# A change to a kernel

A Trainium2 kernel in raw Bass. Each change is traced through the code before it is run; then its result is given, and at the end why.

## The inputs

From the reference program:

~~~python
D_MODEL = 1024
BATCH = 1
SEQ = 256
DEPTH = 2
N_META = 16
BLOCK = 128
N_A_LAYERS = DEPTH // 2
N_B_LAYERS = DEPTH - N_A_LAYERS
CONV_WIDTH = 31
N_HEADS = 8
HEAD_DIM = D_MODEL // (2 * N_HEADS)
V_DIM = 2 * HEAD_DIM
ROT_DIM = HEAD_DIM // 4
ROPE_THETA = 500000.0
PEER_HEADS = 8
PEER_KEYS = 128
PEER_EXPERTS = PEER_KEYS * PEER_KEYS
PEER_HALF = 128
PEER_QDIM = 2 * PEER_HALF
PEER_TOPK = 16
PEER_CHUNK = 128
EPS = 1e-6
N_MIXERS = 3
HEAD_DIM_2 = 64
N_HEADS_2 = D_MODEL // HEAD_DIM_2
D_FF = 4 * D_MODEL
ROPE_THETA_2 = 10000.0
NORM_EPS = 1e-6
NEG_INF = -1e30
NSA_KV_GROUPS = 4
NSA_CMP_LEN = 32
NSA_CMP_STRIDE = 16
NSA_CMP_HIDDEN = 4 * HEAD_DIM_2
NSA_SEL_LEN = 64
NSA_TOP_N = 16
NSA_WINDOW = 512
NSA_SEL_QBLOCK = 32
NSA_FORCE_BONUS = 1000.0
FOX_QBLOCK = 128
SWA_KV_HEADS = 2
SWA_WINDOW = 128
BAND_QBLOCK = 128
N_LAYERS_A = len(range(0, DEPTH, N_MIXERS))
N_LAYERS_B = len(range(1, DEPTH, N_MIXERS))
N_LAYERS_C = len(range(2, DEPTH, N_MIXERS))
def setup_inputs(seed=0):
    out = dict(first_inputs(seed))
    for name, value in second_inputs(seed + 1).items():
        if name != "x":
            out[name + "_2"] = value
    return out
def setup_inputs(seed=0):
    import zlib
    import numpy as np
    out = dict(_drawn_inputs(seed))
    spreads = {}
    factors = {'a_norm_g': 8.0,
     'a_pw1_b': 3.706,
     'a_ln_g': 5.103,
     'a_ln_b': 3.687,
     'kv_norm_g': 6.938,
     'b_norm_g': 8.0,
     'b_lambda_k2': 3.258,
     'b_subln_g': 7.771,
     'f_norm_g': 8.0,
     'f_wq': 3.143,
     'f_subkey1': 3.248,
     'f_subkey2': 3.227,
     'f_u': 3.524,
     'f_v': 3.118,
     'final_norm_g': 5.728}
    for name, (base, spread) in spreads.items():
        noise = np.random.default_rng([zlib.crc32(name.encode()), seed]).standard_normal(out[name].shape)
        drawn = base * np.exp(spread * noise) if base else spread * noise
        out[name] = jnp.asarray(drawn.astype(out[name].dtype))
    for name, factor in factors.items():
        out[name] = (out[name] * factor).astype(out[name].dtype)
    return out
~~~

## The kernel

This version passes the check below. Parts that the changes do not touch are left out, as marked.

~~~python
from contextlib import ExitStack
import numpy as np
import concourse.bass as bass
from concourse import mybir
F32 = mybir.dt.float32
F32R = mybir.dt.float32r
U32 = mybir.dt.uint32
I32 = mybir.dt.int32
ALU = mybir.AluOpType
ACT = mybir.ActivationFunctionType
AX_X = mybir.AxisListType.X
P = 128
D = 1024
NC = D // P
META = 16
SEQ = 256
T0 = META + SEQ
NT = SEQ // P
CONV_W = 31
EPS = 1e-6
HEADS = 8
TOPK = 16
KEYS = 128
# ... lines 24 to 31 left out
NCMP = (SEQ - CMP_L) // CMP_STEP + 1
GROUPS = 4
SCALE = 0.125
ARENA = SEQ * KEYS
META_PICKS = 16
META_DOT, META_GELU, META_ADD = 5, 40, 44
CAND_ROWS = [(0, 1, 16), (1, 1, 8), (2, 1, 5), (3, 1, 4), (4, 1, 3), (5, 3, 2), (8, 8, 1)]
NCAND = sum(na * nb for _, na, nb in CAND_ROWS)
# ... lines 40 to 45 left out
    _at += NC * _n
NVEC = _at
CONST_A = [("ident", P), ("ones", P), ("iota", P), ("meta_sum", META)]
# ... lines 49 to 57 stand in the diff
    ("conv_taps", dict()),
    ("layernorm", dict()),
# ... lines 60 to 66 stand in the diff
    ("norm", dict(gain="b_norm_g", gi=0, tokens=SEQ)),
    ("q_proj", dict(chunks=8)),
    ("diff_attn", dict()),
    ("subln", dict()),
    ("turn_out", dict()),
# ... lines 72 to 78 stand in the diff
    ("nsa_proj", dict(chunks=20)),
    ("nsa_compress", dict(chunks=8)),
    ("nsa_attn", dict()),
    ("turn_out", dict()),
    ("proj_keep", dict(chunks=8)),
    ("norm", dict(gain="norm_g_2", gi=1, tokens=SEQ, into="add")),
    ("norm", dict(gain="norm_g_2", gi=2, tokens=SEQ)),
    ("dense", dict(chunks=2 * FFC, what="mlp", tokens=SEQ, n=FFC, early=0, layer=0)),
    ("norm", dict(gain="norm_g_2", gi=3, tokens=SEQ, into="add")),
# ... lines 88 to 100 left out
    for at, (kind, q) in enumerate(STAGES):
# ... lines 102 to 113 left out
            peer_tiles += len(peer_token_tiles(q["tokens"]))
# ... lines 115 to 119 left out
def peer_token_tiles(tokens):
    return [(META + P * i, P) for i in range(NT)] + ([(0, META)] if tokens > SEQ else [])
def build_program(nc, dram, spill, meta_dram, out):
    stages = lay_out_stages()
    with ExitStack() as ctx:
        def sb(name, shape, dt=F32):
            return ctx.enter_context(nc.sbuf_tensor(name, shape, dt))
        def sem(name):
            return ctx.enter_context(nc.semaphore(name))
        h = sb("h", [P, NC, T0])
        x_hi = sb("x_hi", [P, NC, T0], F32R)
        x_lo = sb("x_lo", [P, NC, T0], F32R)
        ring = sb("ring", [P, CHUNK_SLOTS, D])
        vecs = sb("vecs", [P, NVEC])
        const_a = sb("const_a", [P, sum(n for _, n in CONST_A)])
        w_hi = sb("w_hi", [P, SPLITS, HALF], F32R)
        w_lo = sb("w_lo", [P, SPLITS, HALF], F32R)
        gated_hi = sb("gated_hi", [P, 2, SEQ], F32R)
# ... lines 138 to 143 stand in the diff
        meta_small = sb("meta_small", [P, 3, META_PICKS])
        small = sb("small", [P, 96])
        arena = sb("arena", [P, ARENA])
        banks = ctx.enter_context(nc.psum_tensor("banks", [P, 8, 512], F32))
        cols = {}
        at = 0
        for name, n in CONST_A:
            cols[name] = const_a[:, at:at + n]
            at += n
        ident, ones, iota = cols["ident"], cols["ones"], cols["iota"]
        iota_cand = iota[:, 0:NCAND]
        meta_sum = cols["meta_sum"]
        meta_weight, meta_act, meta_coef = meta_small[:, 0], meta_small[:, 1], meta_small[:, 2]
        class Carve:
            def __init__(self, at=0):
                self.at = at
            def __call__(self, *dims, dt=None):
                n = int(np.prod(dims))
                v = arena[:, self.at:self.at + n]
                self.at += n
                assert self.at <= ARENA
                if dt is not None:
                    v = v.bitcast(dt)
                if len(dims) == 2:
                    v = v.rearrange("p (a b) -> p a b", b=dims[1])
                if len(dims) == 3:
                    v = v.rearrange("p (a b c) -> p a b c", b=dims[1], c=dims[2])
                return v
        top = Carve(ARENA - (NC * T0 + 3 * T0))
        squares = top(NC, T0)
        root, rstd, mean = top(T0), top(T0), top(T0)
        cv = Carve()
        glu_u = cv(NC, CONV_W - 1 + T0)
        conv_y = cv(NC, T0)
        conv_odd = cv(NC, T0)
        glu_sig = cv(2, T0)
# ... lines 180 to 205 stand in the diff
        qT = av(NC, SEQ)
        kT = av(NC, T0)
        v_tok = av(3, D)
# ... lines 209 to 212 left out
        o_tok = av(NT, D)
        o_sq = av(NT, D)
# ... lines 215 to 221 left out
        at = cb_at
# ... lines 223 to 229 left out
        at = cc_at
# ... lines 231 to 264 left out
        early_landed = [sem(f"early_landed{j}") for j in range(4)]
        early_summed, early_act_ready = sem("early_summed"), sem("early_act_ready")
        spill_stored = [sem(f"spill_stored{j}") for j in range(4)]
# ... lines 268 to 293 left out
            "mean_summed", "centred", "var_summed", "ln_root_ready", "ln_scaled"))
        raw_ready, rot_ready, cos_ready, rope_done = (sem(n) for n in ("raw_ready", "rot_ready", "cos_ready", "rope_done"))
# ... lines 296 to 303 stand in the diff
        out_turned, out_hi_ready = sem("out_turned"), sem("out_hi_ready")
        sub_squared, sub_root_ready = sem("sub_squared"), sem("sub_root_ready")
# ... lines 306 to 321 left out
        def plus(base, i, per):
            return base if i is None else i * per + base
        def split_hi(act, hn, i=None):
# ... lines 325 to 327 left out
            act.wait_ge(chunk_landed[slot_of(n)], plus(16 * (n // CHUNK_SLOTS + 1), i, 16 * 8 // CHUNK_SLOTS))
            if hn >= SPLITS:
                act.wait_ge(half_used, plus(hn - SPLITS + 1, i, 16))
            act.activation(w_hi[:, hn % SPLITS], raw_half(hn), ACT.Copy).then_inc(hi_ready, 1)
        def split_lo(dve, hn, i=None):
            if hn >= 2 * N_CHUNKS:
                return
            dve.wait_ge(hi_ready, plus(hn + 1, i, 16))
# ... lines 336 to 342 left out
        class Steps:
            def __init__(self, eng, sem_):
                self.eng, self.sem, self.n = eng, sem_, 0
            def mark(self, ins):
                ins.then_inc(self.sem, 1)
                self.n += 1
                return self.n
            def join(self, n=None):
                self.eng.wait_ge(self.sem, self.n if n is None else n)
            def link(self, ins):
                self.mark(ins)
                self.join()
# ... lines 355 to 396 left out
        def block_rows(eng, kv):
            src = (kcT, vcT)[kv]
            dst = blocks[kv].rearrange("p l (g c) -> p l g c", g=GROUPS)
            for g in range(GROUPS):
                rows = slice(64 * (g % 2), 64 * (g % 2) + 64)
                tokens = src[rows, g // 2].rearrange("p (c l f) -> p l f c", l=8, f=2)
                for par in range(2):
                    for half in range(2):
                        ins = eng.tensor_tensor(
# ... lines 406 to 486 left out
        def _(sp):
# ... lines 488 to 540 left out
            def early_stream(s, first):
                e0, early = s["e0"], s["early"]
                def fetch(k, i=None):
                    sp.dma_start(early_ring[:, k % 4], first(plus(k, i, 4))).then_inc(early_landed[k % 4], 16)
                def store(k, i=None):
                    sp.wait_ge(early_act_ready, plus(e0 + k + 1, i, 4))
                    sp.dma_start(spill[bass.ds(plus(k, i, 4), 1), :, 0:s["tokens"]].rearrange("a p n -> (a p) n"),
                                 early_act[:, k % 4, 0:s["tokens"]]).then_inc(spill_stored[k % 4], 16)
# ... lines 549 to 578 left out
        def _(pe):
# ... lines 580 to 617 left out
            def peer_select(s):
                pe.wait_ge(subkeys_landed, 16 * (s["layer"] + 1))
                tiles = peer_token_tiles(s["tokens"])
                e0, tk_ = s["e0"], tok_slice(SEQ)
# ... lines 622 to 625 left out
                def scores(i):
                    t0, n = tiles[i]
                    if s["pt0"] + i:
                        pe.wait_ge(scores_stored, s["pt0"] + i)
                    if t0 == 0:
                        pe.wait_ge(meta_q_ready, 1)
                        for f in range(2):
                            mm = pe.matmul(banks[:, 0, f * KEYS:(f + 1) * KEYS], meta_q[:, f], subkeys[:, f, :],
                                           start=True, stop=True)
                    for m in range(16 if t0 else 0):
# ... lines 636 to 695 stand in the diff
                def up(b, n, freed, i=None):
                    if freed is not None:
                        pe.wait_ge(act_ready, plus(freed, i, 4))
                    project(n, 6 + b, tokens, i)
                def down(b, n, ready, first, last, i=None, per=4):
                    pe.wait_ge(gated_ready, plus(ready, i, per))
                    for half in range(2):
                        pe.wait_ge(lo_ready, plus(2 * n + half + 1, i, 16))
# ... lines 704 to 818 left out
                def turn(u):
                    pe.wait_ge(exp_done, u0 + u + 1)
                    if u >= 1:
                        pe.wait_ge(turned_stored, u0 + u)
                    for (src, kn, bank, col) in units[u]["turns"]:
                        mm = pe.transpose(banks[0:kn, 4 + bank, col:col + P], src, ident)
                    mm.then_inc(turned, 1)
# ... lines 826 to 885 left out
        def _(act):
# ... lines 887 to 900 left out
            def weigh_taps(list_):
                for c, w in list_:
# ... lines 903 to 911 left out
                    else:
                        ins = act.activation(dst, src, ACT.Copy, scale=tap)
# ... lines 914 to 927 left out
            def layernorm(s):
# ... lines 929 to 937 left out
                for c in range(NC):
                    act.activation(x_hi[:, c], squares[:, c], ACT.Copy).then_inc(x_hi_ready, 1)
            def keep(s, dst, tokens):
                for m in range(s["chunks"] if s["kind"] != "fox_proj" else 16):
                    follow(split_hi, act, s["n0"] + m)
                    act.wait_ge(half_used, 2 * (s["n0"] + m + 1))
                    act.activation(dst(m), banks[:, m % 4, 0:tokens], ACT.Copy).then_inc(bank_free, 1)
            def peer_select(s):
                tiles, e0 = peer_token_tiles(s["tokens"]), s["e0"]
                if len(tiles) > NT:
                    act.activation(meta_q.rearrange("p f (h t) -> p f h t", h=HEADS),
                                   peer_q.rearrange("p (h f) t -> p f h t", f=2)[:, :, :, 0:META], ACT.Copy)\
                       .then_inc(meta_q_ready, 1)
                    act.wait_ge(meta_x_turned, 1)
                    act.activation(meta_row[0:META, 0, :].rearrange("p (a n) -> p a n", a=2), banks[0:META, 4:6, :],
                                   ACT.Copy).then_inc(meta_x_ready, 1)
                for i, (t0, n) in enumerate(tiles):
                    act.wait_ge(tile_scores, s["pt0"] + i + 1)
                    if t0:
                        dst, src = tile_scores_sb[i].rearrange("p (a m) k -> p a (m k)", a=4), banks[:, 0:4, :]
                    else:
# ... lines 959 to 1004 stand in the diff
                func = ACT.Gelu if s["what"] == "peer" else ACT.Relu
                def one(b, k, n, freed, i=None):
                    if n > n0 or i is not None:
                        follow(split_hi, act, n, i)
                    act.wait_ge(half_used, plus(2 * n + 2, i, 16))
                    if freed is not None:
                        act.wait_ge(gated_f32_ready, plus(freed, i, 4))
                    act.activation(act_out[:, b, 0:tokens], banks[:, 6 + b, 0:tokens], func).then_inc(act_ready, 1)
                    if n > n0 or i is not None:
                        split_hi(act, 2 * (n + 1) + SPLITS, i)
                    act.wait_ge(gated_f32_ready, plus(d0 + k + 1, i, 4))
                    act.activation(gated_hi[:, b, 0:tokens], act_gated[:, 0:tokens], ACT.Copy).then_inc(gated_hi_ready, 1)
                    if n > n0 or i is not None:
                        split_hi(act, 2 * (n + 1) + 1 + SPLITS, i)
                def early_one(k, i=None):
                    if k >= 2 or i is not None:
                        split_hi(act, 2 * (n0 + k - 2) + SPLITS, i)
                    act.wait_ge(gated_f32_ready, plus(d0 + k + 1, i, 8))
                    if k >= 2 or i is not None:
                        act.wait_ge(half_used, plus(2 * (n0 + k - 1), i, 16))
                    act.activation(gated_hi[:, k % 2, 0:tokens], act_gated[:, 0:tokens], ACT.Copy).then_inc(gated_hi_ready, 1)
# ... lines 1026 to 1083 left out
            def nsa_compress(s):
# ... lines 1085 to 1087 left out
                for kv in range(2):
# ... lines 1089 to 1091 left out
                    ins = act.activation(hid[:, 2 * kv:2 * kv + 2, 0:GROUPS * NCMP],
# ... lines 1093 to 1097 left out
            def attend(s, units):
                u0 = s["u0"]
                def store(u):
                    act.wait_ge(turned, u0 + u + 1)
                    if u >= 2:
                        act.wait_ge(av_done, u0 + u - 1)
                    for rows, bank, width in units[u]["stores"]:
                        ins = act.activation(probsT[0:rows, u % 2, 512 * bank:512 * bank + width],
                                             banks[0:rows, 4 + bank, 0:width], ACT.Copy)
                    ins.then_inc(turned_stored, 1)
                for u in range(len(units) + 1):
                    if u < len(units):
# ... lines 1110 to 1114 left out
                        for mp in units[u]["maps"]:
                            i = mp["i"]
                            ins = act.activation(mp["e"], banks[:, 2 * (u % 2) + mp["bank"], mp["col"]:mp["col"] + mp["nk"]],
# ... lines 1118 to 1176 left out
        def _(dve):
# ... lines 1178 to 1192 left out
            def conv_in(s):
                for p_ in range(8):
# ... lines 1195 to 1199 left out
                    dve.scalar_tensor_tensor(out=glu_u[:, p_, CONV_W - 1:], in0=banks[:, (2 * p_) % 4, 0:T0],
                                             scalar=vec("a_pw1_b", 0, p_), in1=glu_sig[:, p_ % 2],
                                             op0=ALU.add, op1=ALU.mult).then_inc(glu_done, 1)
            def layernorm(s):
                dve.wait_ge(mean_summed, 1)
                steps.link(dve.tensor_scalar(mean[:, :], banks[:, 0, 0:T0], 1.0 / D, None, ALU.mult))
                dve.tensor_tensor(conv_y[:, :, :], conv_y[:, :, :], mean.unsqueeze(1).broadcast_to([P, NC, T0]),
                                  ALU.subtract).then_inc(centred, 1)
                dve.wait_ge(ln_root_ready, 1)
                steps.link(dve.reciprocal(rstd[:, :], root[:, :]))
                for c in range(NC):
                    dve.tensor_tensor(squares[:, c], conv_y[:, c], rstd[:, :], ALU.mult).then_inc(ln_scaled, 1)
            def proj_add(s):
                tk_ = tok_slice(s["tokens"])
                for m in range(8):
# ... lines 1215 to 1217 left out
                    if s["bias"]:
                        ins = dve.scalar_tensor_tensor(out=dst, in0=src, scalar=vec("a_pw2_b", 0, m), in1=dst,
                                                       op0=ALU.add, op1=ALU.add)
                    else:
                        ins = dve.tensor_tensor(dst, src, dst, ALU.add)
                    ins.then_inc(bank_free, 1)
            def top16(n, src, vals, idx, rest, count):
                for m in range(count):
                    steps.mark(dve.max(vals[0:n, m, 0:8], src(m)))
                steps.join()
                for m in range(count):
                    steps.mark(dve.max_index(idx[0:n, m, 0:8], vals[0:n, m, 0:8], src(m)))
                    steps.mark(dve.match_replace(rest[0:n, m], vals[0:n, m, 0:8], src(m), LOWEST))
                steps.join()
                for m in range(count):
                    steps.mark(dve.max(vals[0:n, m, 8:16], rest[0:n, m]))
                steps.join()
                for m in range(count):
                    last = dve.max_index(idx[0:n, m, 8:16], vals[0:n, m, 8:16], rest[0:n, m])
# ... lines 1237 to 1308 stand in the diff
                def meta_step(k):
                    j, later = divmod(k - META_DOT, 2)
                    if k < META_ADD:
# ... lines 1312 to 1328 left out
                    if j == 0:
                        ins = dve.tensor_scalar(meta_x[:, :], meta_row[:, g % 2], meta_coef[:, 0:1], None, ALU.mult)
                    else:
                        dve.wait_ge(meta_row_used, g)
                        ins = dve.scalar_tensor_tensor(out=meta_x[:, :], in0=meta_row[:, g % 2], scalar=meta_coef[:, j:j + 1],
                                                       in1=meta_x[:, :], op0=ALU.mult, op1=ALU.add)
                    ins.then_inc(meta_added if j == META_PICKS - 1 else meta_row_used, 1)
                def gate(b, step):
                    a, o = act_out[:, b, 0:tokens], act_gated[:, 0:tokens]
                    g = spread[:, 0:tokens, bass.ds(step, 1)].rearrange("p t k -> p (t k)") if s["what"] == "peer" else a
                    dve.tensor_tensor(o, a, g, ALU.mult).then_inc(gated_f32_ready, 1)
                def gated_rest(b):
                    dve.tensor_tensor(gated_lo[:, b, 0:tokens], act_gated[:, 0:tokens], gated_hi[:, b, 0:tokens].bitcast(F32),
                                      ALU.subtract).then_inc(gated_ready, 1)
# ... lines 1343 to 1380 left out
                done = 1
                if s.get("meta"):
                    done = META_ADD // 4 + META_PICKS // 2
# ... lines 1384 to 1545 left out
        def _(pool):
# ... lines 1547 to 1579 left out
            def store_meta_x():
                pool.wait_ge(meta_x_ready, 1)
                pool.dma_start(meta_dram["x"], meta_row[0:META, 0, :]).then_inc(meta_x_stored, 16)
                pool.wait_ge(meta_x_stored, 16)
                x = meta_dram["x"].unsqueeze(0).broadcast_to([HEADS, META, D])
                pool.dma_start(meta_x[:, :], x).then_inc(meta_x_landed, 16)
            def gather_meta(s):
                for g in range(2 * META_PICKS):
# ... lines 1588 to 1590 left out
                        pool.wait_ge(meta_row_used, g - 1)
                    pool.indirect_dma_start(meta_row[:, g % 2], None, table,
# ... lines 1593 to 1614 stand in the diff
                    pool.tensor_tensor(dst(m), raw[:, m % 2, 0:tokens], cos, ALU.mult).then_inc(cos_ready, 1)
            pool.wait_ge(inputs_landed, 64)
# ... lines 1617 to 1661 left out
def rope_constants(rotated, half, theta, n_tokens, first=0):
    inv = np.float32(theta) ** (-np.arange(0, rotated, 2, dtype=np.float32) / np.float32(rotated))
# ... lines 1664 to 1674 left out
def shape_constants():
    q = np.arange(P)
    ident = np.eye(P, dtype=np.float32)
    iota = np.broadcast_to(np.arange(P, dtype=np.float32), (P, P))
# ... lines 1679 to 1691 left out
    return tuple(np.ascontiguousarray(x, dtype=np.float32) for x in (a, b, cc))
def kernel(**inputs):
# ... lines 1694 to 1720 left out
    pos = g["nsa_cmp_pos_2"][0].reshape(2, 16, 2, 64).transpose(3, 0, 2, 1)
# ... lines 1722 to 1764 left out
~~~

## The check

Each version is built for the chip and then run in the instruction-level simulator with its race detector on. The run must end, and the outputs must be finite and agree with the reference within bounds. A version can fail by a data race, a semaphore race, a deadlock, NaN or inf, wrong values, a read of memory that it has not written, or a refusal by the build. The simulator fills memory that was never written with NaN and refuses most reads of bytes that still belong to an earlier tile. The race detector takes semaphore waits and drains, with what follows from them, as order. Queue order serves between TensorE's matmuls and transposes, except in the row-tile case below; on another engine it does not order a compute instruction's write after an earlier compute instruction's read, whatever the distance. It also counts as data races, when nothing orders them, two engines on one PSUM bank and 32-partition quadrant, reads included; two matmuls from different row tiles of one tiling mode into one bank and quadrant; and two Pool instructions in which different Q7 cores both read or both write the same 16 partitions, the cores being counted from each operand's start partition. A wait on an engine's compute instruction covers its earlier compute instructions. Most reads of SBUF or PSUM bytes last written under another tensor's name are refused, padding included.

## Change 1, to the kernel above

~~~diff
--- before.py
+++ after.py
@@ -49,9 +49,11 @@
 CONST_B = [("rope_mat", P), ("rope_cos", T0), ("rope_sin", T0), ("tri", P)]
 CONST_C = [("rope_mat", P), ("rope_cos", SEQ), ("rope_sin", SEQ), ("tri", P), ("cmp_mask", NT * 16), ("row_ok", 2),
            ("head_sel", 16 * SEQ), ("gate_w", NC * 48), ("forget_w", NC * 16)]
-EARLY_PARTS = ((12, 8, 8), (12, 8))
-GATE_LOOPS = 3
-EARLY = tuple(sum(parts) + 4 * GATE_LOOPS for parts in EARLY_PARTS)
+EARLY_FIRST, EARLY_BESIDE = 20, 12
+EARLY = (EARLY_FIRST + EARLY_BESIDE,) * 2
+GROUPS_OF_TWO = SEQ // 2
+EXPS_BEFORE = {8: 0, 16: 1}
+SECOND_FINISH, SECOND_TURN = 48, 52
 STAGES = [
     ("norm", dict(gain="a_norm_g", gi=0, tokens=T0)),
     ("conv_in", dict(chunks=16)),
@@ -60,7 +62,7 @@
     ("proj_add", dict(chunks=8, src="xn", bias=True, tokens=T0)),
     ("norm", dict(gain="f_norm_g", gi=0, tokens=T0)),
     ("peer_query", dict(chunks=16, layer=0, tokens=T0)),
-    ("peer_select", dict(layer=0, tokens=T0, early_parts=EARLY_PARTS[0])),
+    ("peer_select", dict(layer=0, tokens=T0)),
     ("dense", dict(chunks=2 * KEYS - EARLY[0], what="peer", tokens=SEQ, n=KEYS, early=EARLY[0], layer=0, meta=True)),
     ("norm", dict(gain="kv_norm_g", gi=0, tokens=T0)),
     ("kv_proj", dict(chunks=16)),
@@ -72,7 +74,7 @@
     ("proj_add", dict(chunks=8, src="ot", bias=False, tokens=SEQ)),
     ("norm", dict(gain="f_norm_g", gi=1, tokens=SEQ)),
     ("peer_query", dict(chunks=16, layer=1, tokens=SEQ)),
-    ("peer_select", dict(layer=1, tokens=SEQ, early_parts=EARLY_PARTS[1])),
+    ("peer_select", dict(layer=1, tokens=SEQ)),
     ("dense", dict(chunks=2 * KEYS - EARLY[1], what="peer", tokens=SEQ, n=KEYS, early=EARLY[1], layer=1)),
     ("norm", dict(gain="final_norm_g", gi=0, tokens=SEQ, into="h")),
     ("norm", dict(gain="norm_g_2", gi=0, tokens=SEQ)),
@@ -138,6 +140,7 @@
         gated_lo = sb("gated_lo", [P, 2, SEQ], F32R)
         work = sb("work", [P, 1024])
         pick = sb("pick", [P, 3, SEQ])
+        onehot1 = sb("onehot1", [P, 4, 2, KEYS])
         meta_row = sb("meta_row", [P, 2, D])
         meta_x = sb("meta_x", [P, D])
         meta_expert = sb("meta_expert", [P, META_PICKS], I32)
@@ -180,26 +183,36 @@
         products = cv(4, T0)
         taps = cv(CONV_W * NC)
         pv = Carve()
-        peer_q = pv(16, T0)
-        subkeys = pv(2, KEYS)
+        hit0 = pv(HEADS * TOPK, NCAND)
+        pq = Carve()
+        peer_q = pq(16, T0)
+        subkeys = pq(2, KEYS)
+        tile0_scores = pq(16, KEYS)
+        pv.at = max(pv.at, pq.at)
+        tile_scores_sb = [tile0_scores, pv(16, KEYS), pv(2, KEYS)]
+        meta_q = pv(2, META * HEADS)
         tk = dict(vals=pv(16, 16), idx=pv(16, 16, dt=U32), idxf=pv(16, 16), rest=pv(16, KEYS),
-                  cand=pv(HEADS, NCAND), cand_rest=pv(HEADS, NCAND), code=pv(HEADS, NCAND), best=pv(HEADS, TOPK),
-                  pos=pv(HEADS, TOPK, dt=U32), posf=pv(HEADS, TOPK), hit=pv(HEADS * TOPK, NCAND),
-                  picked=pv(P), pickedi=pv(P, dt=I32), k1i=pv(P, dt=I32), k2i=pv(P, dt=I32),
-                  k1=pv(P), k2=pv(P), ex=pv(HEADS, TOPK), tot=pv(HEADS), inv=pv(HEADS), gate=pv(HEADS, TOPK))
-        tile_scores_sb = [pv(16, KEYS) for _ in range(3)]
-        meta_q = pv(2, META * HEADS)
+                  cand=pv(HEADS, NCAND), cand_rest=pv(HEADS, NCAND), best=pv(HEADS, TOPK), pos=pv(HEADS, TOPK, dt=U32))
+        first = dict(tk, hit=hit0, code=pv(HEADS, NCAND), posf=pv(HEADS, TOPK), ex=pv(HEADS, TOPK))
+        extra = dict(tk, vals=pv(2, 16), idx=pv(2, 16, dt=U32), idxf=pv(2, 16), hit=pv(TOPK, NCAND),
+                     code=pv(1, NCAND), posf=pv(1, TOPK), ex=pv(1, TOPK))
+        assert pv.at <= P * KEYS
+        pv.at = P * KEYS
+        second = dict(tk, hit=pv(HEADS * TOPK, NCAND), code=pv(HEADS, NCAND), posf=pv(HEADS, TOPK), ex=pv(HEADS, TOPK))
+        tile_tk = [first, second, extra]
+        pk = dict(picked=pv(P), pickedi=pv(P, dt=I32), k1i=pv(P, dt=I32), k2i=pv(P, dt=I32),
+                  k1=pv(P), k2=pv(P), tot=pv(HEADS), inv=pv(HEADS), gate=pv(HEADS, TOPK))
         def tile_heads(t0):
             return HEADS if t0 else 1
         def tile_rows(t0, n):
             return n if t0 else META * HEADS
+        POOL_GROUPS = range(8, GROUPS_OF_TWO)
         ev = Carve(ARENA - (NC * T0 + 3 * T0) - 4 * D - 4 * T0)
-        assert pv.at <= ev.at and ev.at >= 64 * GATE_LOOPS * KEYS
+        assert pv.at <= ev.at and ev.at >= 2 * 8 * EARLY_BESIDE * KEYS
         early_ring = ev(4, D)
         early_act = ev(4, T0)
         spread = arena[:, :].rearrange("p (t k) -> p t k", k=KEYS)
-        onehot1 = work[:, 0:512].rearrange("p (a t k) -> p a t k", a=2, t=2)
-        onehot2 = work[:, 512:1024].rearrange("p (a t k) -> p a t k", a=2, t=2)
+        onehot2 = work[:, 0:1024].rearrange("p (a t k) -> p a t k", a=4, t=2)
         act_out = work[:, 0:2 * T0].rearrange("p (a t) -> p a t", a=2)
         act_gated = work[:, 2 * T0:3 * T0]
         av = Carve()
@@ -296,8 +309,9 @@
         tile_scores, index_ready, codes_ready, tops_ready, exps_ready, tile_picks, picks_turned, picks_stored = (
             sem(n) for n in ("tile_scores", "index_ready", "codes_ready", "tops_ready", "exps_ready", "tile_picks",
                              "picks_turned", "picks_stored"))
-        onehots_ready, spread_summed, spread_stored = (sem(n) for n in (
-            "onehots_ready", "spread_summed", "spread_stored"))
+        onehots_ready, pool_onehots_ready, spread_summed, spread_stored = (sem(n) for n in (
+            "onehots_ready", "pool_onehots_ready", "spread_summed", "spread_stored"))
+        compared, hit_ready = sem("compared"), sem("hit_ready")
         act_ready, gated_ready = sem("act_ready"), sem("gated_ready")
         scores_ready, max_ready, exp_done, turned, turned_stored, av_done, mixed = (sem(n) for n in (
             "scores_ready", "max_ready", "exp_done", "turned", "turned_stored", "av_done", "mixed"))
@@ -636,60 +650,48 @@
                         mm = pe.matmul(banks[0:n, m // 4, (m % 4) * KEYS:(m % 4 + 1) * KEYS], peer_q[:, m, t0:t0 + n],
                                        subkeys[:, m % 2, :], start=True, stop=True)
                     mm.then_inc(tile_scores, 1)
-                def early(k, i=None, part=range(NC)):
+                def early(k, part=range(NC)):
                     if part[0] == 0:
-                        pe.wait_ge(early_landed[k % 4], plus(16 * ((e0 + k) // 4 + 1), i, 16))
-                        if k >= 2 or i is not None:
-                            pe.wait_ge(early_act_ready, plus(e0 + k - 1, i, 4))
+                        pe.wait_ge(early_landed[k % 4], 16 * ((e0 + k) // 4 + 1))
+                        if k >= 2:
+                            pe.wait_ge(early_act_ready, e0 + k - 1)
                     for c in part:
                         mm = pe.matmul(banks[:, 6 + k % 2, 0:SEQ], early_ring[:, k % 4, c * P:(c + 1) * P],
                                        squares[:, c, tk_], start=c == 0, stop=c == NC - 1)
                     if part[-1] == NC - 1:
                         mm.then_inc(early_summed, 1)
                 def turn(i):
-                    t0, n = tiles[i]
-                    pe.wait_ge(tile_picks, s["pt0"] + i + 1)
+                    pe.wait_ge(tile_picks, s["pt0"] + (len(tiles) if i else 1))
                     if i:
                         pe.wait_ge(picks_stored, s["pk0"] + i)
                     elif len(tiles) > NT:
                         pe.wait_ge(meta_x_ready, 1)
-                    for j, src in enumerate((tk["k1"], tk["k2"], tk["gate"].rearrange("p a b -> p (a b)"))):
-                        mm = pe.transpose(banks[:, 4, j * P:j * P + n], src[0:n, :], ident[0:n, 0:n])
+                    for j, src in enumerate((pk["k1"], pk["k2"], pk["gate"].rearrange("p a b -> p (a b)"))):
+                        mm = pe.transpose(banks[:, 4, j * P:(j + 1) * P], src, ident)
                     mm.then_inc(picks_turned, 1)
-                def group(g, i=None):
-                    pe.wait_ge(onehots_ready, plus(s["gg0"] + g + 1, i, 32))
-                    if g >= 2 or i is not None:
-                        pe.wait_ge(spread_stored, plus(s["gg0"] + g - 1, i, 32))
+                def group(g):
+                    pe.wait_ge(onehots_ready, s["gg0"] + g + 1)
+                    if g in POOL_GROUPS:
+                        pe.wait_ge(pool_onehots_ready, len(POOL_GROUPS) * s["k"] + POOL_GROUPS.index(g) + 1)
+                    if g >= 4:
+                        pe.wait_ge(spread_stored, s["gg0"] + g - 3)
                     for t in range(2):
-                        mm = pe.matmul(banks[:, g % 2, t * KEYS:(t + 1) * KEYS], onehot1[:, g % 2, t], onehot2[:, g % 2, t],
+                        mm = pe.matmul(banks[:, g % 4, t * KEYS:(t + 1) * KEYS], onehot1[:, g % 4, t], onehot2[:, g % 4, t],
                                        start=True, stop=True)
                     mm.then_inc(spread_summed, 1)
                 if len(tiles) > NT:
                     turn_meta_x()
                 for i in range(len(tiles)):
                     scores(i)
-                done = 0
-                for t, part in enumerate(s["early_parts"]):
-                    if t == 0:
-                        for k in range(4):
-                            early(k)
-                        done += 4
-                        part -= 4
-                    with pe.Fori(done // 4, (done + part) // 4) as i:
-                        for k in range(4):
-                            early(k, i)
-                    done += part
-                    if t < NT:
-                        turn(t)
-                def both(i=None):
-                    for g in range(32):
-                        group(g, i)
-                        early(done + g // 8, i, [g % 8])
-                both()
-                with pe.Fori(1, GATE_LOOPS) as i:
-                    both(i)
-                for g in range(32 * GATE_LOOPS, SEQ // 2):
+                for k in range(EARLY_FIRST):
+                    early(k)
+                turn(0)
+                for g in range(GROUPS_OF_TWO):
+                    if g == SECOND_TURN:
+                        turn(1)
                     group(g)
+                    if g < 8 * EARLY_BESIDE:
+                        early(EARLY_FIRST + g // 8, [g % 8])
             def dense(s):
                 n0, d0, tokens, early = s["n0"], s["d0"], s["tokens"], s["early"]
                 a0, steps = s["a0"], s["n"] - early
@@ -959,46 +961,39 @@
                         dst = tile_scores_sb[i][:, 0:2].rearrange("p f k -> p (f k)")
                         src = banks[:, 0, 0:2 * KEYS]
                     act.activation(dst, src, ACT.Copy).then_inc(scores_stored, 1)
-                def early(k, i=None):
-                    act.wait_ge(early_summed, plus(e0 + k + 1, i, 4))
-                    if k >= 4 or i is not None:
-                        act.wait_ge(spill_stored[k % 4], plus(16 * ((e0 + k) // 4), i, 16))
+                def early(k):
+                    act.wait_ge(early_summed, e0 + k + 1)
+                    if k >= 4:
+                        act.wait_ge(spill_stored[k % 4], 16 * ((e0 + k) // 4))
                     act.activation(early_act[:, k % 4, 0:SEQ], banks[:, 6 + k % 2, 0:SEQ], ACT.Gelu)\
                        .then_inc(early_act_ready, 1)
-                def store(g, i=None):
-                    act.wait_ge(spread_summed, plus(s["gg0"] + g + 1, i, 32))
-                    at = plus(256 * g, i, 32 * 256)
-                    act.activation(arena[:, bass.ds(at, 256)], banks[:, g % 2, 0:256], ACT.Copy).then_inc(spread_stored, 1)
-                done = 0
-                for t, part in enumerate(s["early_parts"]):
-                    if t == 0:
-                        for k in range(4):
-                            early(k)
-                        done += 4
-                        part -= 4
-                    with act.Fori(done // 4, (done + part - 4) // 4) as i:
-                        for k in range(4):
-                            early(k, i)
-                    done += part
-                    t0, n = tiles[t]
-                    act.wait_ge(tops_ready, s["pt0"] + t + 1)
-                    ex = tk["ex"][:, 0:tile_heads(t0)]
+                def store(g):
+                    act.wait_ge(spread_summed, s["gg0"] + g + 1)
+                    act.activation(arena[:, 256 * g:256 * (g + 1)], banks[:, g % 4, 0:256], ACT.Copy).then_inc(spread_stored, 1)
+                def exps(i):
+                    act.wait_ge(tops_ready, s["pt0"] + i + 1)
+                    ex = tile_tk[i]["ex"]
                     act.activation(ex, ex, ACT.Exp).then_inc(exps_ready, 1)
-                    for k in range(done - 4, done):
-                        early(k)
-                    if t < NT:
-                        act.wait_ge(picks_turned, s["pk0"] + t + 1)
-                        src = banks[:, 4, 0:3 * P].rearrange("p (j t) -> p j t", j=3)
-                        act.activation(pick[:, :, t * P:(t + 1) * P], src, ACT.Copy).then_inc(picks_stored, 1)
-                with act.Fori(0, GATE_LOOPS) as i:
-                    for j in range(4):
-                        for g in range(8 * j, 8 * j + 8):
-                            store(g, i)
-                        early(done + j, i)
-                for j in range(4):
-                    act.wait_ge(spill_stored[j], 4 * (e0 + done + 4 * GATE_LOOPS))
-                for g in range(32 * GATE_LOOPS, SEQ // 2):
+                def store_picks(t):
+                    act.wait_ge(picks_turned, s["pk0"] + t + 1)
+                    src = banks[:, 4, 0:3 * P].rearrange("p (j t) -> p j t", j=3)
+                    act.activation(pick[:, :, t * P:(t + 1) * P], src, ACT.Copy).then_inc(picks_stored, 1)
+                for k in range(EARLY_FIRST):
+                    if k in EXPS_BEFORE:
+                        exps(EXPS_BEFORE[k])
+                    early(k)
+                if len(tiles) > NT:
+                    exps(NT)
+                store_picks(0)
+                for g in range(GROUPS_OF_TWO):
+                    if g == SECOND_TURN:
+                        store_picks(1)
+                    if g == 8 * EARLY_BESIDE:
+                        for j in range(4):
+                            act.wait_ge(spill_stored[j], 4 * (e0 + EARLY_FIRST + EARLY_BESIDE))
                     store(g)
+                    if g < 8 * EARLY_BESIDE and g % 8 == 7:
+                        early(EARLY_FIRST + g // 8)
             def dense(s):
                 n0, d0, tokens, early = s["n0"], s["d0"], s["tokens"], s["early"]
                 steps_ = s["n"] - early
@@ -1237,72 +1232,83 @@
                     if m < count - 1:
                         steps.mark(last)
                 return last
-            def peer_topk(s):
-                for i, (t0, n) in enumerate(peer_token_tiles(s["tokens"])):
-                    k = s["pt0"] + i
-                    nh, n = tile_heads(t0), tile_rows(t0, n)
-                    picks = nh * TOPK
+            def peer_select(s):
+                tiles = peer_token_tiles(s["tokens"])
+                def tops(i):
+                    t0, n = tiles[i]
+                    k, nh, tk = s["pt0"] + i, tile_heads(t0), tile_tk[i]
                     dve.wait_ge(scores_stored, k + 1)
-                    src = lambda m: tile_scores_sb[i][0:n, m]
-                    if i:
+                    if i == 1:
                         dve.wait_ge(codes_ready, k)
-                    top16(n, src, tk["vals"], tk["idx"], tk["rest"], 2 * nh).then_inc(index_ready, 1)
+                    top16(P, lambda m: tile_scores_sb[i][:, m], tk["vals"], tk["idx"], tk["rest"], 2 * nh)\
+                        .then_inc(index_ready, 1)
                     at = 0
-                    v = tk["vals"][0:n, 0:2 * nh].rearrange("p (h f) r -> p h f r", f=2)
+                    v = tk["vals"].rearrange("p (h f) r -> p h f r", f=2)
                     for a, na, nb in CAND_ROWS:
-                        o = tk["cand"][0:n, 0:nh, at:at + na * nb].rearrange("p h (a b) -> p h a b", b=nb)
-                        steps.mark(dve.tensor_tensor(o, v[:, :, 0, a:a + na].unsqueeze(3).broadcast_to([n, nh, na, nb]),
-                                                     v[:, :, 1, 0:nb].unsqueeze(2).broadcast_to([n, nh, na, nb]), ALU.add))
+                        o = tk["cand"][:, 0:nh, at:at + na * nb].rearrange("p h (a b) -> p h a b", b=nb)
+                        steps.mark(dve.tensor_tensor(o, v[:, :, 0, a:a + na].unsqueeze(3).broadcast_to([P, nh, na, nb]),
+                                                     v[:, :, 1, 0:nb].unsqueeze(2).broadcast_to([P, nh, na, nb]), ALU.add))
                         at += na * nb
                     steps.join()
-                    steps.link(top16(n, lambda m: tk["cand"][0:n, m], tk["best"], tk["pos"], tk["cand_rest"], nh))
-                    best = tk["best"][0:n, 0:nh]
-                    ex = tk["ex"][0:n, 0:nh]
-                    dve.tensor_tensor(ex, best, best[:, :, 0:1].broadcast_to([n, nh, TOPK]), ALU.subtract)\
+                    steps.link(top16(P, lambda m: tk["cand"][:, m], tk["best"], tk["pos"], tk["cand_rest"], nh))
+                    best = tk["best"][:, 0:nh]
+                    steps.link(dve.tensor_copy(tk["posf"], tk["pos"][:, 0:nh]))
+                    dve.tensor_tensor(tk["ex"], best, best[:, :, 0:1].broadcast_to([P, nh, TOPK]), ALU.subtract)\
                        .then_inc(tops_ready, 1)
-                    steps.link(dve.tensor_copy(tk["posf"][0:n, 0:nh], tk["pos"][0:n, 0:nh]))
-                    hit = tk["hit"][0:n, 0:picks]
-                    flat = tk["posf"][0:n, 0:nh].rearrange("p h j -> p (h j)")
-                    steps.link(dve.tensor_tensor(hit, iota_cand[0:n].unsqueeze(1).broadcast_to([n, picks, NCAND]),
-                                                 flat.unsqueeze(2).broadcast_to([n, picks, NCAND]), ALU.is_equal))
-                    dve.wait_ge(codes_ready, k + 1)
-                    hit4 = hit.rearrange("p (h j) c -> p h j c", h=nh)
-                    steps.link(dve.tensor_tensor(hit4, hit4, tk["code"][0:n, 0:nh].unsqueeze(2)
-                                                 .broadcast_to([n, nh, TOPK, NCAND]), ALU.mult))
-                    steps.link(dve.reduce_sum(tk["picked"][0:n, 0:picks], hit, AX_X))
-                    codes = tk["pickedi"] if t0 else meta_expert
-                    steps.link(dve.tensor_copy(codes[0:n, 0:picks], tk["picked"][0:n, 0:picks]))
+                    if i == 0:
+                        dve.wait_ge(tile_scores, s["pt0"] + len(tiles))
+                    picks = nh * TOPK
+                    flat = tk["posf"].rearrange("p h j -> p (h j)")
+                    dve.tensor_tensor(tk["hit"], iota_cand.unsqueeze(1).broadcast_to([P, picks, NCAND]),
+                                      flat.unsqueeze(2).broadcast_to([P, picks, NCAND]), ALU.is_equal).then_inc(compared, 1)
+                def finish(i):
+                    t0, n = tiles[i]
+                    k, nh, tk = s["pt0"] + i, tile_heads(t0), tile_tk[i]
+                    picks = nh * TOPK
+                    if t0:
+                        dve.wait_ge(hit_ready, s["pk0"] + i + 1)
+                    else:
+                        dve.wait_ge(compared, k + 1)
+                        dve.wait_ge(codes_ready, k + 1)
+                        steps.link(dve.tensor_tensor(tk["hit"], tk["hit"], tk["code"].broadcast_to([P, TOPK, NCAND]), ALU.mult))
+                    steps.link(dve.reduce_sum(pk["picked"][:, 0:picks], tk["hit"], AX_X))
+                    codes = pk["pickedi"] if t0 else meta_expert[:, :]
+                    steps.link(dve.tensor_copy(codes, pk["picked"][:, 0:picks]))
                     if t0:
                         if i:
                             dve.wait_ge(picks_turned, s["pk0"] + i)
-                        steps.mark(dve.tensor_scalar(tk["k1i"][0:n], codes[0:n], 7, None, ALU.logical_shift_right))
-                        steps.link(dve.tensor_scalar(tk["k2i"][0:n], codes[0:n], 127, None, ALU.bitwise_and))
-                        steps.mark(dve.tensor_copy(tk["k1"][0:n], tk["k1i"][0:n]))
-                        steps.mark(dve.tensor_copy(tk["k2"][0:n], tk["k2i"][0:n]))
+                        steps.mark(dve.tensor_scalar(pk["k1i"], codes, 7, None, ALU.logical_shift_right))
+                        steps.link(dve.tensor_scalar(pk["k2i"], codes, 127, None, ALU.bitwise_and))
+                        steps.mark(dve.tensor_copy(pk["k1"], pk["k1i"]))
+                        steps.mark(dve.tensor_copy(pk["k2"], pk["k2i"]))
                     dve.wait_ge(exps_ready, k + 1)
-                    steps.link(dve.reduce_sum(tk["tot"][0:n, 0:nh], ex, AX_X))
-                    steps.link(dve.reciprocal(tk["inv"][0:n, 0:nh], tk["tot"][0:n, 0:nh]))
-                    gates_out = tk["gate"] if t0 else meta_weight.unsqueeze(1)
-                    dve.tensor_tensor(gates_out, ex, tk["inv"][0:n, 0:nh].unsqueeze(2).broadcast_to([n, nh, TOPK]), ALU.mult)\
+                    steps.link(dve.reduce_sum(pk["tot"][:, 0:nh], tk["ex"], AX_X))
+                    steps.link(dve.reciprocal(pk["inv"][:, 0:nh], pk["tot"][:, 0:nh]))
+                    gates_out = pk["gate"] if t0 else meta_weight.unsqueeze(1)
+                    dve.tensor_tensor(gates_out, tk["ex"], pk["inv"][:, 0:nh].unsqueeze(2).broadcast_to([P, nh, TOPK]), ALU.mult)\
                        .then_inc(tile_picks, 1)
-            def peer_select(s):
-                peer_topk(s)
-                dve.wait_ge(picks_stored, s["pk0"] + NT)
-                def groups(i, first=False):
-                    for b in range(2):
-                        if not first:
-                            dve.wait_ge(spread_summed, i * 2 + (b + s["gg0"] - 1))
-                        at = i * 4 + 2 * b
-                        dve.tensor_tensor(onehot1[:, b], iota.unsqueeze(1).broadcast_to([P, 2, KEYS]),
-                                          pick[:, 0, bass.ds(at, 2)].unsqueeze(2).broadcast_to([P, 2, KEYS]), ALU.is_equal)
-                        for t in range(2):
-                            at = i * 4 + (2 * b + t)
-                            ins = dve.tensor_scalar(onehot2[:, b, t], iota, pick[:, 1, bass.ds(at, 1)],
-                                                    pick[:, 2, bass.ds(at, 1)], ALU.is_equal, ALU.mult)
-                        ins.then_inc(onehots_ready, 1)
-                groups(0, first=True)
-                with dve.Fori(1, SEQ // 4) as i:
-                    groups(i)
+                def onehots(g):
+                    if g >= 4:
+                        dve.wait_ge(spread_summed, s["gg0"] + g - 3)
+                    b, at = g % 4, 2 * g
+                    dve.tensor_tensor(onehot1[:, b], iota.unsqueeze(1).broadcast_to([P, 2, KEYS]),
+                                      pick[:, 0, at:at + 2].unsqueeze(2).broadcast_to([P, 2, KEYS]), ALU.is_equal)
+                    for t in range(1 if g in POOL_GROUPS else 2):
+                        ins = dve.tensor_scalar(onehot2[:, b, t], iota, pick[:, 1, at + t:at + t + 1],
+                                                pick[:, 2, at + t:at + t + 1], ALU.is_equal, ALU.mult)
+                    ins.then_inc(onehots_ready, 1)
+                for i in range(len(tiles)):
+                    tops(i)
+                finish(0)
+                if len(tiles) > NT:
+                    finish(NT)
+                dve.wait_ge(picks_stored, s["pk0"] + 1)
+                for g in range(GROUPS_OF_TWO):
+                    if g == SECOND_FINISH:
+                        finish(1)
+                    if g == GROUPS_OF_TWO // 2:
+                        dve.wait_ge(picks_stored, s["pk0"] + 2)
+                    onehots(g)
             def dense(s):
                 n0, d0, tokens, early = s["n0"], s["d0"], s["tokens"], s["early"]
                 a0, steps_ = s["a0"], s["n"] - early
@@ -1593,22 +1599,39 @@
                                             bass.IndirectOffsetOnAxis(ap=meta_expert[:, j:j + 1], axis=0))\
                         .then_inc(meta_row_landed[g % 2], 16)
             def peer_topk(s):
-                for i, (t0, n) in enumerate(peer_token_tiles(s["tokens"])):
-                    k = s["pt0"] + i
-                    pool.wait_ge(index_ready, k + 1)
-                    nh, n = tile_heads(t0), tile_rows(t0, n)
-                    steps.link(pool.tensor_copy(tk["idxf"][0:n, 0:2 * nh], tk["idx"][0:n, 0:2 * nh]))
-                    f = tk["idxf"][0:n, 0:2 * nh].rearrange("p (h f) r -> p h f r", f=2)
+                tiles = peer_token_tiles(s["tokens"])
+                def codes(i):
+                    t0, n = tiles[i]
+                    nh, tk = tile_heads(t0), tile_tk[i]
+                    pool.wait_ge(index_ready, s["pt0"] + i + 1)
+                    steps.link(pool.tensor_copy(tk["idxf"], tk["idx"]))
+                    f = tk["idxf"].rearrange("p (h f) r -> p h f r", f=2)
                     steps.link(pool.tensor_scalar(f[:, :, 0], f[:, :, 0], float(KEYS), None, ALU.mult))
-                    if i:
-                        pool.wait_ge(tile_picks, k)
                     at = 0
                     for a, na, nb in CAND_ROWS:
-                        o = tk["code"][0:n, 0:nh, at:at + na * nb].rearrange("p h (a b) -> p h a b", b=nb)
-                        ins = pool.tensor_tensor(o, f[:, :, 0, a:a + na].unsqueeze(3).broadcast_to([n, nh, na, nb]),
-                                                 f[:, :, 1, 0:nb].unsqueeze(2).broadcast_to([n, nh, na, nb]), ALU.add)
+                        o = tk["code"][:, :, at:at + na * nb].rearrange("p h (a b) -> p h a b", b=nb)
+                        ins = pool.tensor_tensor(o, f[:, :, 0, a:a + na].unsqueeze(3).broadcast_to([P, nh, na, nb]),
+                                                 f[:, :, 1, 0:nb].unsqueeze(2).broadcast_to([P, nh, na, nb]), ALU.add)
                         at += na * nb
                     ins.then_inc(codes_ready, 1)
+                def hits(i):
+                    k, tk = s["pt0"] + i, tile_tk[i]
+                    pool.wait_ge(compared, k + 1)
+                    pool.wait_ge(codes_ready, k + 1)
+                    hit4 = tk["hit"].rearrange("p (h j) c -> p h j c", h=HEADS)
+                    pool.tensor_tensor(hit4, hit4, tk["code"].unsqueeze(2).broadcast_to([P, HEADS, TOPK, NCAND]), ALU.mult)\
+                        .then_inc(hit_ready, 1)
+                codes(0)
+                hits(0)
+                for i in range(1, len(tiles)):
+                    codes(i)
+                hits(1)
+                for g in POOL_GROUPS:
+                    pool.wait_ge(picks_stored, s["pk0"] + (1 if g < GROUPS_OF_TWO // 2 else 2))
+                    pool.wait_ge(spread_summed, s["gg0"] + g - 3)
+                    at = 2 * g
+                    pool.tensor_scalar(onehot2[:, g % 4, 1], iota, pick[:, 1, at + 1:at + 2], pick[:, 2, at + 1:at + 2],
+                                       ALU.is_equal, ALU.mult).then_inc(pool_onehots_ready, 1)
             def rope(s, m_count, tokens, dst, cos):
                 for m in range(m_count):
                     pool.wait_ge(raw_ready, s["r0"] + m + 1)
~~~

### Trace

1. The hunks in order:
   - Constants: `EARLY` becomes (32, 32), formerly (40, 32). The points 48 and 52 appear.
   - STAGES loses `early_parts`.
   - SBUF gains `onehot1` [P,4,2,128].
   - The arena is carved anew: `hit0` aliases `peer_q`, `subkeys` and `tile0_scores`. `tile_tk` gives each tile its own `hit`, `code`, `posf`, `ex`. `onehot2` takes all of `work`.
   - Semaphores `pool_onehots_ready`, `compared`, `hit_ready` are added.
   - PE unrolls, uses banks 0..3 for groups, and turns tile 1 at group 52.
   - ACT is reordered to match.
   - DVE splits into `tops`, `finish`, `onehots`.
   - Pool takes the code multiply and one `onehot2` half.

2. Arena sums, in floats. NCAND = 16+8+5+4+3+6+8 = 50, so `hit0` is 0..6400. `peer_q` is 0..4352, `subkeys` ends at 4608, `tile0_scores` at 6656. The other scores end at 8960 and `meta_q` at 9216. Shared `vals`, `idx`, `idxf` end at 9984, `rest` at 12032, `pos` at 13088. First extras end at 13744, the meta tile's at 14722, below 16384. Second runs from 16384 by 6400+400+128+128 to 23440, and `pk` adds 912: 24352. `ev` starts at 29776-4096-1088 = 24592. Both asserts hold: 24352 <= 24592 and 24592 >= 24576.

3. SBUF grows 4096 bytes. The printed tensors, without `ring`, `w_hi`/`w_lo` and `vecs`, come to 187072 bytes. The hidden sizes are CHUNK_SLOTS, SPLITS, HALF and NVEC. With 24 KiB for ring and halves the sum is 211648 plus `vecs`. The total cannot be formed from the print, so a risk stays.

4. Can `hit0` overwrite live data? Tile 0's compare follows `dve.wait_ge(tile_scores, s["pt0"] + len(tiles))`, so all PE reads of `peer_q` and `subkeys` are over. ACT's read of `peer_q` into `meta_q` precedes through `meta_q_ready`. DVE's reads of `tile0_scores` are joined inside `top16`. Ordered.

5. Shared buffers in `tops`. Tile 1 rewrites `idx` after `dve.wait_ge(codes_ready, k)`, so Pool's `codes(0)` has read it. The meta tile has its own `idx`, so needs no wait. `rest`, `cand` and `best` are rewritten after joins that cover earlier DVE instructions. `posf` is linked before the compare reads it.

6. Pool `codes(1)` rewrites shared `idxf`, which `codes(0)` read, and queue order does not protect a write after a read. Between them stands `hits(0)` with `pool.wait_ge(codes_ready, k + 1)`, which waits on `codes(0)`'s last instruction. That wait also orders Pool's write of `code` before its read, as the Trainium skill's GPSIMD page requires between Q7 cores. All operands start at partition 0. `codes(2)` uses its own `idxf`.

7. `finish` order in layer 0 is 0, 2, 1, so `tile_picks` reaches pt0+1, +2, +3. `turn(0)` asks for +1; `turn(1)` asks for `len(tiles)` = 3; in layer 1 it asks for 2. Any unprinted meta-row wait is unseen, but the meta finish now comes earlier than the third increment. `hit_ready` counts two per layer, matching pk0+1 and pk0+2. `exps_ready` runs 0, 1, 2 on ACT, and each wait k+1 means that tile.

8. `pk` is reused. `finish(1)` waits `picks_turned` pk0+1 before `k1`, `k2`, `gate` are rewritten. `inv`, read by an unlinked gate multiply, is rewritten in the next finish only after several links covering it. Meta shapes agree: `code` [P,1,50] broadcasts to [P,16,50], `ex` and `meta_weight.unsqueeze(1)` are [P,1,16].

9. Is there a wait cycle? PE runs scores, then 20 early chunks that need only SP and ACT. ACT pauses before chunk 8 for `tops(0)` and before 16 for `tops(1)`, which needs Pool `codes(0)`. `exps(2)` needs `tops(2)`, which needs `scores_stored`. DVE `finish(0)` needs `hits(0)` and `exps(0)`, then PE turns. At 48 DVE finishes tile 1; at 52 PE turns and ACT stores; DVE waits `picks_stored` pk0+2 only at 64. No cycle.

10. Group slots: g=4 reuses bank 0 after `spread_stored` gg0+1, i.e. `store(0)`. g=127 waits for gg0+124, `store(123)`. `onehots(4)` waits `spread_summed` gg0+1. Pool's first, g=8, writes slot 0 half 1 after gg0+5, when PE has read group 4; DVE wrote that half at g=4, also ordered. PE waits for both producers. `pool_onehots_ready` has 120 increments per layer, matching `len(POOL_GROUPS) * s["k"]`, if hidden `lay_out_stages` supplies `k` as layer index; that line is left out.

11. Could spread stores overwrite picks still in use? `finish(0)` ends before `onehots(0)`. In layer 1 nothing in DVE waits for Pool `codes(1)` before groups begin. Stores 0..7 touch only 0..2048, finished `hit0`. Store 8 follows PE's wait on Pool's g=8 instruction, which covers `codes(1)` and `hits(1)`, well before `idx` at store 37. Store 48 starts at 12288, after `finish(1)`. Store 64 starts at 16384, after both `finish(1)` and `turn(1)`. This suspicion is answered by the `pool_onehots_ready` wait.

12. Early area: store 95 ends at 24576, below `early_ring`. Store 96 follows ACT's early 31 and four `spill_stored` waits of 4*(e0+32), which is 128 then 256, the full counts per slot. PE early k=20 waits `early_act_ready` e0+19. ACT k=4 in layer 1 waits 16*9 = 144, the slot's ninth store. SP's loop body is left out.

13. Banks: scores' banks 0..3 were read before `tops`, hence before group 0. Bank 4 is rewritten by `turn(1)` after `picks_stored` pk0+1. Early uses 6 and 7. ACT's `store(g)` reads a bank only after `spread_summed`. No shared bank is unordered.

14. `pick` columns: groups 0..63 read 0..127, and 64 on wait for the second half, on DVE and Pool alike. `onehot2` in `work` gives way to `act_out` only after `store(127)`, which has waited for PE. Pool's `tensor_scalar` takes two fp32 pointer scalars in SBUF; no PSUM operand reaches Pool.

15. No fault was found in the printed lines. The riskiest new access is ACT's store over shared `idx`/`idxf` while Pool may still run tile 1 in layer 1; `pe.wait_ge(pool_onehots_ready, ...)` at g=8 closes it. What remains open is the SBUF total, the key `k`, and Pool's legality for the compare. The forecast is a pass.

Verdict before the run: it passes the check (chance of passing: 80 in 100).

### Result

The version passed the check. It also gave the right result on a Trainium2 chip.

## Why change 1 passed

A near version read memory that it had not written, or went out of bounds:

~~~text
RuntimeError: Attempt to read data for sbuf tensor arena (id: 24) accessed memory that's uninitialized
~~~

From that version to this one (the hunks that bear on the fault; 4 others are left out):

~~~diff
--- before.py
+++ after.py
@@ -1253,7 +1253,13 @@
                     steps.link(top16(P, lambda m: tk["cand"][:, m], tk["best"], tk["pos"], tk["cand_rest"], nh))
                     best = tk["best"][:, 0:nh]
-                    dve.tensor_copy(tk["posf"], tk["pos"][:, 0:nh]).then_inc(pos_ready, 1)
+                    steps.link(dve.tensor_copy(tk["posf"], tk["pos"][:, 0:nh]))
                     dve.tensor_tensor(tk["ex"], best, best[:, :, 0:1].broadcast_to([P, nh, TOPK]), ALU.subtract)\
                        .then_inc(tops_ready, 1)
+                    if i == 0:
+                        dve.wait_ge(tile_scores, s["pt0"] + len(tiles))
+                    picks = nh * TOPK
+                    flat = tk["posf"].rearrange("p h j -> p (h j)")
+                    dve.tensor_tensor(tk["hit"], iota_cand.unsqueeze(1).broadcast_to([P, picks, NCAND]),
+                                      flat.unsqueeze(2).broadcast_to([P, picks, NCAND]), ALU.is_equal).then_inc(compared, 1)
                 def finish(i):
                     t0, n = tiles[i]
@@ -1263,8 +1269,5 @@
                         dve.wait_ge(hit_ready, s["pk0"] + i + 1)
                     else:
-                        flat = tk["posf"].rearrange("p h j -> p (h j)")
-                        dve.wait_ge(pos_ready, k + 1)
-                        steps.link(dve.tensor_tensor(tk["hit"], iota_cand.unsqueeze(1).broadcast_to([P, picks, NCAND]),
-                                                     flat.unsqueeze(2).broadcast_to([P, picks, NCAND]), ALU.is_equal))
+                        dve.wait_ge(compared, k + 1)
                         dve.wait_ge(codes_ready, k + 1)
                         steps.link(dve.tensor_tensor(tk["hit"], tk["hit"], tk["code"].broadcast_to([P, TOPK, NCAND]), ALU.mult))
@@ -1615,8 +1617,5 @@
                 def hits(i):
                     k, tk = s["pt0"] + i, tile_tk[i]
-                    if i == 0:
-                        pool.wait_ge(tile_scores, s["pt0"] + len(tiles))
-                    pool.wait_ge(pos_ready, k + 1)
-                    flat = tk["posf"].rearrange("p h j -> p (h j)")
+                    pool.wait_ge(compared, k + 1)
                     pool.wait_ge(codes_ready, k + 1)
                     hit4 = tk["hit"].rearrange("p (h j) c -> p h j c", h=HEADS)
~~~

The new order lets Pool multiply `hit` in place for tiles 0 and 1, so something must write `hit` first. In this version `tops` does so on DVE: the `ALU.is_equal` into `tk["hit"]` ends with `.then_inc(compared, 1)`, and `hits` runs `pool.wait_ge(compared, k + 1)` before the multiply.

The near version waits on `pos_ready`, forms `flat`, which no line shown there uses, waits on `codes_ready`, and goes on to `hit4` and the multiply with no compare between. Its only compare into `hit` stands in the `else` branch of `finish`, so it serves the meta tile alone. No printed line writes `hit` for tiles 0 and 1 before that multiply.

The message names `arena` but not the instruction. The likely read is `hits(1)` in layer 0. Tile 1's `hit` covers floats 16384 to 22784, while the printed conv buffers end at 8648, the other select buffers of that layer below 16384 or from 22784 up, and `squares` starts at 29776. Tile 0's `hit0` lies over `peer_q`, `subkeys` and `tile0_scores`, already written under `arena`, so its multiply would take old values without this message.

The deciding rule is the check's: most reads of memory never written are refused, a multiply's among them. That the compare is missing follows from the code.

The trace in hindsight. The forecast was right. Step 6 overstates its source: the Trainium skill's GPSIMD page asks for a wait where a different Q7 core wrote the partitions, and here all operands start at partition 0, so each core reads what it wrote itself. Step 4 orders tile 0's compare after the PE reads of `peer_q` and `subkeys`, and step 6 orders `code` before `hits`. Neither step quotes `pool.wait_ge(compared, k + 1)` nor asks who first writes tile 1's `hit`, the place where the near version broke, so the real risk was closed only in part. Step 11's chain through `pool_onehots_ready` holds on recount: `idx` starts at 9472, which is store 37. Step 3 assumed 24 KiB for hidden sizes, and steps 10 and 12 leaned on left-out lines (`k` and the SP loop). The pass settles the space total and Pool's acceptance of the compare; the chip's right result supports both there.

To carry over. When an in-place multiply moves to another engine, find for every tile the instruction that first writes the operand and the wait joining the two; a region aliasing older data can hide a missing producer that a fresh region exposes.
